# A change to a kernel

A Trainium2 kernel in raw Bass. Each change is traced through the code before it is run; then its result is given, and at the end why.

## The inputs

From the reference program:

~~~python
D_MODEL = 1024
BATCH = 1
SEQ = 1024
DEPTH = 1
CHUNK = 64
WINDOW = 128
WIN_CHUNKS = WINDOW // CHUNK
HEAD_DIM = 64
N_Q_HEADS = 8
N_KV_HEADS = 2
Q_PER_KV = N_Q_HEADS // N_KV_HEADS
ATTN_WIDTH = N_Q_HEADS * HEAD_DIM
KV_WIDTH = N_KV_HEADS * HEAD_DIM
ROPE_THETA = 10000.0
CONV_WIDTH = D_MODEL // 2
CONV_K = 3
D_FF = 2816
FFN_RES = 0.5
ALPHA = (2.0 * DEPTH) ** 0.25
BETA = (8.0 * DEPTH) ** -0.25
LN_EPS = 1e-5
N_COND = 9
MAX_OFFSET = 1 << 14
SPLIT_Q = ATTN_WIDTH
SPLIT_K = SPLIT_Q + KV_WIDTH
SPLIT_V = SPLIT_K + KV_WIDTH
SPLIT_CB = SPLIT_V + CONV_WIDTH
SPLIT_CC = SPLIT_CB + CONV_WIDTH
SPLIT_CX = SPLIT_CC + CONV_WIDTH
SPLIT_GA = SPLIT_CX + D_MODEL
IN_WIDTH = SPLIT_GA + D_MODEL
kernel_name = "hybrid_swa_shortconv_macaron_encoder"
~~~

The reference program's inputs, by name, type and shape:

~~~text
x: float32 [1, 1024, 1024]
c: float32 [1, 1024]
positions: int32 [1, 1024]
w_cond: float32 [1, 1024, 9216]
b_cond: float32 [1, 9216]
ffn1_w1: float32 [1, 1024, 2816]
ffn1_w3: float32 [1, 1024, 2816]
ffn1_w2: float32 [1, 2816, 1024]
ln1_g: float32 [1, 1024]
ln1_b: float32 [1, 1024]
w_in: float32 [1, 1024, 4352]
attn_sinks: float32 [1, 8]
conv_w: float32 [1, 3, 512]
w_branch_attn: float32 [1, 512, 1024]
w_branch_conv: float32 [1, 512, 1024]
w_out: float32 [1, 1024, 1024]
ln2_g: float32 [1, 1024]
ln2_b: float32 [1, 1024]
ffn2_w1: float32 [1, 1024, 2816]
ffn2_w3: float32 [1, 1024, 2816]
ffn2_w2: float32 [1, 2816, 1024]
ln3_g: float32 [1, 1024]
ln3_b: float32 [1, 1024]
~~~

## The kernel

This version passes the check below. Parts that the changes do not touch are left out, as marked.

~~~python
from contextlib import ExitStack
import concourse.bass as bass
from concourse import mybir
import numpy as np
F32 = mybir.dt.float32
F32R = mybir.dt.float32r
I32 = mybir.dt.int32
ALU = mybir.AluOpType
ACT = mybir.ActivationFunctionType
AX = mybir.AxisListType
P = 128
D = 1024
SEQ = 1024
HALF = SEQ // 2
KD = D // P
D_FF = 2816
FF_TILES = D_FF // P
CHUNK = 64
HEAD_DIM = 64
Q_HEADS = 8
Q_TILES = Q_HEADS * HEAD_DIM // P
CONV_WIDTH = D // 2
CONV_TILES = CONV_WIDTH // P
CONV_K = 3
N_COND = 9
# ... lines 26 to 32 left out
FF_STEPS = FF_TILES // 2
UP_FFN = 2 * FF_TILES
PROJ = 2 + Q_TILES + 3 * CONV_TILES
# ... lines 36 to 38 left out
HALF_STEP = 8
UPB_MIX = [UP_FFN + 4, UP_FFN + 4 + UP_MIX]
UPB_FFN2 = UP_FFN + 4 + 2 * UP_MIX
# ... lines 42 to 49 stand in the diff
PC_SIGN = PC_INV + 1
PC_ONE = PC_SIGN + 1
PC_EPS = PC_ONE + 1
PC_ALL = PC_EPS + 1
TWO_PI = 2.0 * np.pi
CW1 = 6.28125
CW2 = float(np.floor((TWO_PI - CW1) * 2.0 ** 19) / 2.0 ** 19)
# ... lines 57 to 63 stand in the diff
        at = [nc.sbuf_base + (-nc.sbuf_base) % 32]
        def place(name, shape, dt=F32, offset=None):
            size = 4 * int(np.prod(shape[1:]))
            if offset is None:
                offset = at[0]
                at[0] = offset + size + (-size) % 32
            return nc.alloc_sbuf_tensor_at(name, shape, dt, offset=offset), offset + size + (-size) % 32
        res, _ = place("res", [P, KD, SEQ])
        h_hi, _ = place("h_hi", [P, KD, SEQ], F32R)
        h_lo, _ = place("h_lo", [P, KD, SEQ], F32R)
        up_raw, _ = place("up_raw", [P, 2, KD, P])
        up_hi, _ = place("up_hi", [P, 2, KD, P], F32R)
        up_lo, _ = place("up_lo", [P, 2, KD, P], F32R)
        dn_raw, _ = place("dn_raw", [P, 2, D])
        dn_hi, _ = place("dn_hi", [P, 2, D], F32R)
        dn_lo, _ = place("dn_lo", [P, 2, D], F32R)
        tmp, _ = place("tmp", [P, 4, HALF])
        cos_t, _ = place("cos_t", [P, SEQ])
        sin_t, _ = place("sin_t", [P, SEQ])
        mean_m, _ = place("mean_m", [P, P])
        eye, _ = place("eye", [P, P])
# ... lines 85 to 91 stand in the diff
        ucarry, _ = place("ucarry", [P, CONV_TILES, CONV_K - 1])
        shared = at[0]
# ... lines 94 to 100 stand in the diff
        turns, o = place("turns", [P, SEQ], F32, o)
        attn_hi, o = place("attn_hi", [P, Q_TILES, HALF], F32R, shared)
        attn_lo, o = place("attn_lo", [P, Q_TILES, HALF], F32R, o)
        conv_hi, o = place("conv_hi", [P, CONV_TILES, HALF], F32R, o)
        conv_lo, o = place("conv_lo", [P, CONV_TILES, HALF], F32R, o)
        q_at = o
        qT, o = place("qT", [P, Q_TILES, HALF], F32, q_at)
        mg_hi, o2 = place("mg_hi", [P, 2, HALF], F32R, q_at)
        mg_lo, _ = place("mg_lo", [P, 2, HALF], F32R, o2)
        kT, o = place("kT", [P, CHUNK + HALF], F32, o)
        vT, o = place("vT", [P, CHUNK + HALF], F32, o)
        ln_at = o
        vband, o = place("vband", [P, HALF // CHUNK, P], F32, o)
        ubuf, o = place("ubuf", [P, CONV_K - 1 + HALF], F32, o)
        prob, o = place("prob", [P, 2, Q_TILES, P], F32, o)
        probT, o = place("probT", [P, 2, Q_TILES, P], F32, o)
        o2 = ln_at
        presum, o2 = place("presum", [P, 2, HALF], F32, o2)
        rstd, o2 = place("rstd", [P, HALF], F32, o2)
# ... lines 120 to 132 stand in the diff
        up_hi_done = sem("up_hi_done")
        up_lo_done = sem("up_lo_done")
        dn_hi_done = sem("dn_hi_done")
        dn_lo_done = sem("dn_lo_done")
        up_mm = sem("up_mm")
        dn_mm = sem("dn_mm")
        dn_acc = sem("dn_acc")
        gate_read = sem("gate_read")
        prod_done = sem("prod_done")
        g_hi_done = sem("g_hi_done")
# ... lines 143 to 149 stand in the diff
        trig_done = sem("trig_done")
        sin_ready = sem("sin_ready")
        ln_sum = sem("ln_sum")
# ... lines 153 to 160 left out
        pre_h = sem("pre_h")
        hhi_done = sem("hhi_done")
        h_ready = sem("h_ready")
# ... lines 164 to 191 left out
        DNB_MIX = [FF_TILES, FF_TILES + KD]
        DNB_FFN2 = FF_TILES + 2 * KD
        TL_MIX = [TL_FFN, TL_FFN + KD]
        TL_FFN2 = TL_FFN + 2 * KD
        GR_MIX = [TL_FFN, TL_FFN + 2 * KD]
        GR_FFN2 = TL_FFN + 4 * KD
        CH_MIX = [FF_STEPS, FF_STEPS + MIX_STEPS]
# ... lines 199 to 205 left out
        LEAD = 3
        PAIR_ORDER = [(0, k) for k in range(LEAD)]
        for k in range(KD):
            PAIR_ORDER += [(1, k)] + ([(0, k + LEAD)] if k + LEAD < KD else [])
        def halves(hf):
            return slice(hf * HALF, (hf + 1) * HALF)
        block = ctx.enter_context(nc.Block())
        @block.sync
        def _(sp):
            def load_up(u, slot, src):
                if not isinstance(u, int) or u >= 2:
                    sp.wait_ge(up_lo_done, u - 1)
                sp.dma_start(up_raw[:, slot, :, :].rearrange("p k f -> p (k f)"),
                             up_w[bass.ds(src, 1), :, :].rearrange("a p n -> (a p) n"))\
                    .then_inc(up_in[slot], 16)
            def load_down(d, slot, src):
                if not isinstance(d, int) or d >= 2:
                    sp.wait_ge(dn_lo_done, d - 1)
                sp.dma_start(dn_raw[:, slot, :],
                             down_w[bass.ds(src, 1), :, :].rearrange("a p n -> (a p) n"))\
                    .then_inc(dn_in[slot], 16)
            def load_cond(n, slot, v, k):
                if not isinstance(n, int) or n >= 4:
                    sp.wait_ge(crow_used, n - 3)
                sp.dma_start(crow[:, slot, :],
# ... lines 231 to 246 stand in the diff
                    load_up(c * 4 + ub, 0, c * 4 + sb)
                    load_up(c * 4 + (ub + 1), 1, c * 4 + (sb + 1))
                if cond:
                    for k in range(KD):
                        load_cond(c * KD + (KD + k), k % 4, c + 1, k)
                for s in range(2):
                    load_down(c * 2 + (db + s), s, c * 2 + (dsb + s))
                load_up(c * 4 + (ub + 2), 0, c * 4 + (sb + 2))
                load_up(c * 4 + (ub + 3), 1, c * 4 + (sb + 3))
# ... lines 256 to 261 left out
            LAST = FF_STEPS - 1
# ... lines 263 to 268 left out
            for hf in range(2):
                ub, db = UPB_MIX[hf], DNB_MIX[hf]
# ... lines 271 to 285 left out
            for hf in range(2):
                for k in range(KD):
                    sp.wait_ge(y_ready, hf * KD + k + 1)
                    sp.dma_start(out[:, k, halves(hf)], res[:, k, halves(hf)]).then_inc(stored, 16)
            sp.wait_ge(stored, 16 * 2 * KD)
        @block.gpsimd
        def _(pool):
# ... lines 293 to 338 left out
        def _(act):
            def split_up(u, slot, turn_of):
                act.wait_ge(up_in[slot], turn_of * 16 + 16)
                if not isinstance(u, int) or u >= 2:
                    act.wait_ge(up_mm, u - 1)
                act.activation(up_hi[:, slot, :, :], up_raw[:, slot, :, :], ACT.Copy)\
                    .then_inc(up_hi_done, 1)
# ... lines 346 to 352 left out
            def high_h(i, ks):
                for k in ks:
                    act.wait_ge(pre_h, i * KD + k + 1)
                    act.activation(h_hi[:, k, halves(i % 2)], ln_tmp[:, k % 4, :], ACT.Copy)\
                        .then_inc(hhi_done, 1)
# ... lines 358 to 379 left out
            def root(i):
                act.wait_ge(ln_sqmm, SQ_MM[i + 1])
                act.activation(rstd[:, :], ps[:, LN_BANKS[i][1], :], ACT.Sqrt,
                               bias=par[:, PC_EPS:PC_EPS + 1]).then_inc(ln_std, 1)
            def load_root_table():
                act.activation(root_warm[:, :], par[:, PC_ONE:PC_ONE + 1], ACT.Sqrt)
            def gate_tile(t, s, chunk, down, src_done, dst):
                act.wait_ge(prod_done, t + 1)
                if down and s == 0:
                    act.wait_ge(dn_mm, chunk * KD)
                act.activation(dst, src_done, ACT.Copy).then_inc(g_hi_done, 1)
            def ffn_step(c, ub, tb, cb, down):
                for s in range(2):
                    t = c * 2 + (tb + s)
                    split_up(c * 4 + (ub + 2 + 2 * s), 0, c * 2 + (ub // 2 + 1 + s))
                    if not isinstance(t, int) or t >= 1:
                        act.wait_ge(prod_done, t)
                    act.wait_ge(up_mm, c * 4 + (ub + 1 + 2 * s))
                    act.activation(tmp[:, 0:2, :], ps[:, 0:2, :], ACT.Silu).then_inc(gate_read, 1)
                    if s == 0:
                        split_up(c * 4 + (ub + 3), 1, c * 2 + (ub // 2 + 1))
                    gate_tile(t, s, c + cb, down, tmp[:, 2:4, :],
                              g_hi[:, s, :].rearrange("p (a t) -> p a t", a=2))
                    if s == 0:
                        split_down(c + cb)
                split_up(c * 4 + (ub + 5), 1, c * 2 + (ub // 2 + 2))
            def half_silu(u, t):
                act.wait_ge(prod_done, t)
                act.wait_ge(up_mm, u + 1)
                act.activation(tmp[:, 0, :], ps[:, 0, :], ACT.Silu).then_inc(gate_read, 1)
# ... lines 410 to 413 left out
            def last_step(u, t, chunk, i, more):
                for n in range(3):
# ... lines 416 to 418 left out
                    half_gate(n, t + n, chunk)
                    if n == 0:
                        split_down(chunk)
# ... lines 422 to 424 left out
                if more:
                    split(u + 8)
                root(i)
# ... lines 428 to 439 stand in the diff
            act.wait_ge(rope_steps, 15)
            act.activation(sin_t[:, :], ang[:, :], ACT.Sin).then_inc(trig_done, 1)
            LAST = FF_STEPS - 1
            with act.Fori(1, LAST) as c:
                ffn_step(c, 0, 0, 0, True)
            last_step(4 * LAST, 2 * LAST, LAST, 0, True)
            ln_high_h(0, range(KD), coef[:, C_H1S, :], coef[:, C_H1B, :])
            for hf in range(2):
                ub = UPB_MIX[hf]
                for p in range(PROJ):
# ... lines 450 to 468 left out
                    if 0 <= m < N_CH:
# ... lines 470 to 473 left out
                        for j in range(Q_TILES):
                            act.activation(prob[:, a % 2, j, :], ps[:, 4 + a % 2, j * P:(j + 1) * P],
                                           ACT.Exp, bias=small[:, a % 2, 1, j:j + 1], scale=SCALE,
                                           accum_out=small[:, a % 2, 3, j:j + 1])
# ... lines 478 to 488 left out
                mb, tb, cb = ub + PROJ, TL_MIX[hf], CH_MIX[hf]
# ... lines 490 to 550 left out
            def add_bias(i):
                for k in range(KD):
# ... lines 553 to 555 left out
                    act.activation(r, r, ACT.Identity, bias=par[:, b:b + 1]).then_inc(y_ready, 1)
# ... lines 557 to 561 left out
        def _(dve):
            def split_down(chunk):
                for s in range(2):
# ... lines 565 to 604 stand in the diff
            def ln_low_h(i, k):
                dve.wait_ge(hhi_done, (i + 2) * KD + k + 1)
                low_h(i, k).then_inc(h_ready, 1)
            def ln_input(i):
                dve.wait_ge(ln_rstd, i + 1)
                for k in range(KD + 2):
                    if k < KD:
                        r = res[:, k, halves(i % 2)]
                        dve.tensor_tensor(r, r, rstd[:, :], ALU.mult).then_inc(ln_normed, 1)
                    if k >= 2:
                        ln_low_h(i, k - 2)
            def scale_residual(i, scale, bias):
                for k in range(KD):
                    r = res[:, k, halves(i % 2)]
                    dve.wait_ge(pre_h, (i + 2) * KD + k + 1)
                    dve.tensor_scalar(r, r, scale[:, k:k + 1], bias[:, k:k + 1], ALU.mult,
                                      ALU.add).then_inc(r_scaled, 1)
            def centre(i, k):
                r = res[:, k, halves(i % 2)]
# ... lines 624 to 626 left out
                    .then_inc(ln_centred, 1)
            def inverse(i):
                dve.wait_ge(ln_std, i + 1)
# ... lines 630 to 642 stand in the diff
                    dve.wait_ge(up_mm, c * 4 + (ub + 2 + 2 * s))
                    if not isinstance(t, int) or t >= 1:
                        dve.wait_ge(g_ready, t)
                    dve.tensor_tensor(tmp[:, 2:4, :], tmp[:, 0:2, :], ps[:, 2:4, :], ALU.mult)\
                        .then_inc(prod_done, 1)
                    if down and s == 0:
                        if down == "half":
                            for m in range(KD):
                                add_half(m, 1, 4 + m % 4, dn_mm, (c + (cb - 1)) * KD, gate, dn_acc)
                        else:
                            add_down(c + (cb - 1), gate)
                    dve.wait_ge(g_hi_done, t + 1)
                    dve.tensor_tensor(g_lo[:, s, :].rearrange("p (a t) -> p a t", a=2),
                                      tmp[:, 2:4, :],
                                      g_hi[:, s, :].bitcast(F32).rearrange("p (a t) -> p a t", a=2),
                                      ALU.subtract).then_inc(g_ready, 1)
                    if s == 0:
                        split_down(c + cb)
            def half_product(u, t, g):
                dve.wait_ge(gate_read, g + 1)
                dve.wait_ge(up_mm, u + 2)
                dve.wait_ge(g_ready, t)
                dve.tensor_tensor(tmp[:, 2, :], tmp[:, 0, :], ps[:, 1, :], ALU.mult)\
                    .then_inc(prod_done, 1)
# ... lines 667 to 672 left out
            def add_down(chunk, gate):
                for m in range(KD):
                    dve.wait_ge(dn_mm, chunk * KD + (m + 1))
                    r = res[:, m, :].rearrange("p (a t) -> p a t", a=2)
                    b = 4 + 2 * (m % 2)
                    dve.scalar_tensor_tensor(out=r, in0=ps[:, b:b + 2, :], scalar=gate[:, m:m + 1],
                                             in1=r, op0=ALU.mult, op1=ALU.add).then_inc(dn_acc, 1)
            def add_half(m, hf, bank, mm, before, gate, acc):
                dve.wait_ge(mm, before + m + 1)
                r = res[:, m, halves(hf)]
                dve.scalar_tensor_tensor(out=r, in0=ps[:, bank, :], scalar=gate[:, m:m + 1], in1=r,
                                         op0=ALU.mult, op1=ALU.add).then_inc(acc, 1)
            def last_step(u, t, g, chunk, gate, halves_before, i, low):
# ... lines 686 to 697 left out
                half_low(3, t + 3)
                inverse(i)
# ... lines 700 to 720 stand in the diff
                dve.tensor_scalar(r, r, ALPHA, None, ALU.mult).then_inc(r_scaled, 1)
            dve.wait_ge(pos_in, 16)
            dve.tensor_copy(ang[:, :], pos_i[:, :]).then_inc(rope_steps, 1)
            dve.wait_ge(rope_steps, 1)
            dve.tensor_scalar(ang[:, :], ang[:, :], par[:, PC_INV:PC_INV + 1], None, ALU.mult)\
# ... lines 726 to 752 left out
            ffn_step(0, 0, 0, 0, 0, coef[:, C_G1, :], False)
            with dve.Fori(1, N_COND - 1) as c:
                ffn_step(c, 0, 0, 0, 0, coef[:, C_G1, :], True, cond=True)
            LAST = FF_STEPS - 1
            with dve.Fori(N_COND - 1, LAST) as c:
                ffn_step(c, 0, 0, 0, 0, coef[:, C_G1, :], True)
# ... lines 759 to 765 stand in the diff
                g = par[:, PC_LN + ln * KD:PC_LN + (ln + 1) * KD]
                b = par[:, PC_LN + (ln + 1) * KD:PC_LN + (ln + 2) * KD]
                dve.tensor_scalar(coef[:, one, :], mod[:, sc, :], 1.0, None, ALU.add)\
                    .then_inc(coef_done, 1)
                dve.wait_ge(coef_done, coefs + 1)
                dve.tensor_tensor(coef[:, hs, :], coef[:, one, :], g, ALU.mult)\
                    .then_inc(coef_done, 1)
                dve.tensor_tensor(coef[:, hb, :], coef[:, one, :], b, ALU.mult)\
                    .then_inc(coef_done, 1)
                dve.tensor_scalar(coef[:, rs, :], g, ALPHA, None, ALU.mult).then_inc(coef_done, 1)
                dve.tensor_scalar(coef[:, rb, :], b, ALPHA, None, ALU.mult).then_inc(coef_done, 1)
                dve.wait_ge(coef_done, coefs + 3)
                dve.tensor_tensor(coef[:, hb, :], coef[:, hb, :], mod[:, sh, :], ALU.add)\
                    .then_inc(coef_done, 1)
                coefs += 6
            dve.tensor_scalar(coef[:, C_G3, :], mod[:, 8, :], FFN_RES, None, ALU.mult)\
                .then_inc(coef_done, 1)
# ... lines 783 to 786 left out
            dve.wait_ge(coef_done, coefs)
# ... lines 788 to 792 left out
            for hf in range(2):
                ub = UPB_MIX[hf]
# ... lines 795 to 804 left out
                def add_rope(dst, slot, n, reads):
                    dve.wait_ge(dve_step, n)
                    dve.wait_ge(proj_read, reads)
                    dve.tensor_tensor(dst, dst, tmp[:, slot, :], ALU.add).then_inc(qkv_ready, 1)
# ... lines 809 to 923 left out
                mb, tb, gb, cb = ub + PROJ, TL_MIX[hf], GR_MIX[hf], CH_MIX[hf]
# ... lines 925 to 1002 left out
            def scale_output(i):
                dve.wait_ge(ln_rstd, i + 1)
                for k in range(KD):
                    r = res[:, k, halves(i % 2)]
                    g = PC_LN + 4 * KD + k
                    dve.scalar_tensor_tensor(out=r, in0=r, scalar=par[:, g:g + 1], in1=rstd[:, :],
                                             op0=ALU.mult, op1=ALU.mult).then_inc(ln_scaled, 1)
# ... lines 1010 to 1017 left out
        def _(pe):
            def passes(w_hi, w_lo, v_hi, v_lo):
                return ((w_hi, v_hi), (w_hi, v_lo), (w_lo, v_hi))
            def up_granule(u, slot, half_list, out_of, ks=range(KD), v_hi=h_hi, v_lo=h_lo,
                           last=True, tokens=None, ready=None, ready_at=None, k_of=None,
                           begin=0, end=KD - 1):
                for hf in half_list:
                    toks = halves(hf) if tokens is None else tokens
                    for k in ks:
                        if ready is not None:
                            pe.wait_ge(ready, ready_at(hf, k))
                        kv = k if k_of is None else k_of(k)
                        for n, (w, v) in enumerate(passes(up_hi, up_lo, v_hi, v_lo)):
                            mm = pe.matmul(out_of(hf), w[:, slot, k, :], v[:, kv, toks],
                                           start=(k == begin and n == 0),
# ... lines 1033 to 1041 stand in the diff
                    for n, (w, v) in enumerate(passes(up_hi, up_lo, h_hi, h_lo)):
                        if slot == 1 and k == 0 and n == 0:
                            pe.wait_ge(up_lo_done, u + 2)
                        mm = pe.matmul(ps[:, banks[slot], :], w[:, slot, k, :],
                                       v[:, k, halves(hf)], start=(k == 0 and n == 0),
                                       stop=(k == KD - 1 and n == 2))
                    if last and k == KD - 1:
                        mm.then_inc(up_mm, 1)
            def down_tile(m, half_list, out_of, v_hi, v_lo, toks_of):
                for hf in half_list:
                    for s in range(2):
                        for n, (w, v) in enumerate(passes(dn_hi, dn_lo, v_hi, v_lo)):
                            mm = pe.matmul(out_of(hf), w[:, s, m * P:(m + 1) * P],
# ... lines 1055 to 1076 stand in the diff
                    if s == 0:
                        pe.wait_ge(gate_read, g)
                    else:
                        pe.wait_ge(prod_done, t)
                    for k in range(KD):
                        up_granule(None, s, [n // 2], lambda hf: ps[:, s, :], ks=[k],
                                   ready=None if s else ready,
                                   ready_at=lambda hf, k: 5 * KD + k + 1, last=(k == KD - 1))
                        then(k)
            def half_down(m, hf, ss, bank, mm_sem):
                for s in ss:
                    for j, (w, v) in enumerate(passes(dn_hi, dn_lo, g_hi, g_lo)):
                        mm = pe.matmul(ps[:, bank, :], w[:, s, m * P:(m + 1) * P],
                                       v[:, s, halves(hf)], start=(s == 0 and j == 0),
                                       stop=(s == 1 and j == 2))
                if ss[-1] == 1:
                    mm.then_inc(mm_sem, 1)
            def first_half_down(chunk, t, halves_before):
                pe.wait_ge(dn_lo_done, chunk * 2 + 2)
                pe.wait_ge(g_ready, t + 2)
                pe.wait_ge(dn_acc, chunk * KD)
# ... lines 1098 to 1101 left out
            def last_step(u, t, g, chunk, more, halves_before, i):
# ... lines 1103 to 1112 left out
                for m in range(6):
                    if m == 4:
                        pe.wait_ge(prod_done, t + 4)
                    half_down(m, 1, (0,), LAST_BANKS[m], dn_mm)
                pe.wait_ge(g_ready, t + 4)
                for m in range(KD):
# ... lines 1119 to 1147 stand in the diff
                        for m in range(KD):
                            if m < 4:
                                pe.wait_ge(half_acc, KD + 5 + m)
                            else:
# ... lines 1152 to 1158 stand in the diff
                    pe.wait_ge(ln_centred, i * KD)
                pe.matmul(ps[:, LN_BANKS[i][0], :], mean_m[:, :], presum[:, i % 2, :], start=True,
                          stop=True).then_inc(ln_mean, 1)
            def mean_square(i, k):
                pe.wait_ge(ln_sq, i * KD + k + 1)
                if k == 0 and i > 0:
# ... lines 1165 to 1185 stand in the diff
                acc0 = CH_MIX[hf] * KD
                def project(hf, p):
                    u = UPB_MIX[hf] + p
                    pe.wait_ge(up_lo_done, u + 1)
                    if p >= 4:
                        pe.wait_ge(proj_read, hf * PROJ + p - 3)
                    elif hf == 1:
                        pe.wait_ge(prod_done, TL_MIX[1])
                    elif p == 2:
                        pe.wait_ge(ln_std, 1)
                    up_granule(u, u % 2, [hf], lambda h: ps[:, p % 4, :],
                               ready=h_ready if p == 0 else None,
                               ready_at=lambda h, k: (2 + h) * KD + k + 1)
                for p in range(PROJ):
                    m = p - ATT_FIRST
                    if p == 3:
                        pe.wait_ge(proj_read, hf * PROJ + 2)
                        pe.wait_ge(dn_acc, acc0)
                        for n in range(N_CH):
                            mm = pe.transpose(ps[:, 6 + n // 4, (n % 4) * P:(n % 4 + 1) * P],
                                              vT[:, n * CHUNK:n * CHUNK + P], eye[:, :])
                        mm.then_inc(vband_mm, 1)
                    if 0 <= m - LAG_V < N_CH:
# ... lines 1209 to 1214 left out
                        for g in range(2):
                            rows = slice(g * HEAD_DIM, (g + 1) * HEAD_DIM)
                            mm = pe.matmul(ps[rows, 7, 0:Q_TILES * CHUNK], vband[:, v, rows],
                                           probT[:, a % 2, :, rows], start=True, stop=True)
                        mm.then_inc(av_mm, 1)
                    if 0 <= m - LAG_T < N_CH:
# ... lines 1221 to 1225 left out
                        for j in range(Q_TILES):
                            mm = pe.transpose(ps[:, 6, j * P:(j + 1) * P], prob[:, a % 2, j, :],
                                              eye[:, :])
                        mm.then_inc(probT_mm, 1)
                    if 0 <= m < N_CH:
# ... lines 1231 to 1234 left out
                        for j in range(Q_TILES):
                            for g in range(2):
                                rows = slice(g * HEAD_DIM, (g + 1) * HEAD_DIM)
                                mm = pe.matmul(ps[rows, 4 + a % 2, j * P:(j + 1) * P],
                                               qT[rows, j, m * CHUNK:(m + 1) * CHUNK],
                                               kT[rows, m * CHUNK:m * CHUNK + P],
                                               start=True, stop=True)
                        mm.then_inc(score_mm, 1)
# ... lines 1243 to 1249 stand in the diff
                pe.wait_ge(proj_read, (hf + 1) * PROJ)
                def merge_down(chunk):
                    pe.wait_ge(dn_lo_done, chunk * 2 + 2)
                    pe.wait_ge(g_ready, chunk * 2 + (2 + TL_MIX[0] - 2 * CH_MIX[0]))
                    for m in range(KD):
                        pe.wait_ge(dn_acc, chunk * KD + (m - 3))
                        down_tile(m, [hf], lambda h: ps[:, 4 + m % 4, :], mg_hi, mg_lo,
                                  lambda h: slice(0, HALF))
                def merge_step(i, down):
                    for s in range(2):
                        t = i * 2 + (tb + s)
                        for b in range(2):
                            slot = (3 * s + b) % 2
                            pe.wait_ge(up_lo_done, i * 6 + (mb + 3 * s + b + 1))
                            pe.wait_ge(gate_read, i * 4 + (gb + 2 * s + b - 1))
# ... lines 1265 to 1267 left out
                        slot = (3 * s + 2) % 2
                        pe.wait_ge(up_lo_done, i * 6 + (mb + 3 * s + 3))
                        pe.wait_ge(prod_done, t)
# ... lines 1271 to 1296 left out
            up_granule(None, 0, [0], lambda hf: ps[:, 0, :], ready=h_ready,
                       ready_at=lambda hf, k: 4 * KD + k + 1)
# ... lines 1299 to 1323 left out
def kernel(**inputs):
# ... lines 1325 to 1329 left out
    def columns(v):
        return v.reshape(-1, P).T
# ... lines 1332 to 1340 left out
    up_w = np.concatenate([
        interleaved(tiles_of(w["ffn1_w1"]), tiles_of(w["ffn1_w3"])),
        tiles_of(kv_w), tiles_of(q_w[:, pair]),
        interleaved(tiles_of(gate_c), tiles_of(conv_x), tiles_of(gate_b)),
# ... lines 1345 to 1357 stand in the diff
           np.full((P, 1), LN_EPS, f32)], axis=1)
# ... lines 1359 to 1365 stand in the diff
    nc = bacc.Bacc("TRN2", target_bir_lowering=False, num_devices=1, dynamic_dma_scratch_size=1024)
    args = [nc.dram_tensor(n, v.shape, mybir.dt.from_np(v.dtype), kind="ExternalInput").ap()
            for n, v in arrays.items()]
    out = nc.dram_tensor("out_t", (P, KD, SEQ), F32, kind="ExternalOutput").ap()
    encoder_block(nc, *args, out)
    got = run_bass_kernel_spmd(nc, [arrays], core_ids=[0]).results[0]["out_t"]
    return got.transpose(2, 1, 0).reshape(1, SEQ, D)
~~~

## The check

Each version is built for the chip and then run in the instruction-level simulator with its race detector on. The run must end, and the outputs must be finite and agree with the reference within bounds. A version can fail by a data race, a semaphore race, a deadlock, NaN or inf, wrong values, a read of memory that it has not written, or a refusal by the build. The simulator fills memory that was never written with NaN and refuses most reads of bytes that still belong to an earlier tile.

## Change 1, to the kernel above

~~~diff
--- before.py
+++ after.py
@@ -42,8 +42,7 @@
 UP_TOTAL = UPB_FFN2 + UP_FFN + 8
 TL_FFN = FF_TILES + 2
 PC_BCOND = 0
-PC_C = PC_BCOND + N_COND * KD
-PC_LN = PC_C + KD
+PC_LN = PC_BCOND + N_COND * KD
 PC_CONV = PC_LN + 6 * KD
 PC_SINK = PC_CONV + CONV_K * CONV_TILES
 PC_INV = PC_SINK + Q_TILES
@@ -57,7 +56,7 @@
 CW3 = float(np.float32(TWO_PI - CW1 - CW2))
 ROUND = float(1.5 * 2.0 ** 23)
 PI_BELOW = float(np.nextafter(np.float32(np.pi), np.float32(0)))
-def encoder_block(nc, x, pos, table, mean_w, w_cond, up_w, down_w, out):
+def encoder_block(nc, x, c_row, pos, table, mean_w, w_cond, up_w, down_w, out):
     with ExitStack() as ctx:
         def sem(name):
             return ctx.enter_context(nc.semaphore(name))
@@ -85,7 +84,6 @@
         par, _ = place("par", [P, PC_ALL])
         mod, _ = place("mod", [P, N_COND, KD])
         coef, _ = place("coef", [P, 16, KD])
-        cs, _ = place("cs", [P, KD])
         negsink, _ = place("negsink", [P, Q_TILES])
         small, _ = place("small", [P, 2, 6, Q_TILES])
         root_warm, _ = place("root_warm", [P, 1])
@@ -94,7 +92,7 @@
         g_hi, o = place("g_hi", [P, 2, SEQ], F32R, shared)
         g_lo, o = place("g_lo", [P, 2, SEQ], F32R, o)
         crow, o = place("crow", [P, 4, D], F32, o)
-        cacc, o = place("cacc", [P, D], F32, o)
+        silu_c, o = place("silu_c", [P, D], F32, o)
         pos_i, o = place("pos_i", [P, SEQ], I32, o)
         ang, o = place("ang", [P, SEQ], F32, o)
         turn, o = place("turn", [P, SEQ], F32, o)
@@ -120,13 +118,15 @@
         ln_tmp, o2 = place("ln_tmp", [P, 4, HALF], F32, o2)
         assert max(o, o2) <= nc.sbuf_usable_end
         ps = ctx.enter_context(nc.psum_tensor("ps", [P, 8, 512], F32))
-        (C_SC0, C_H1S, C_H1B, C_R1S, C_R1B, C_H2S, C_H2B, C_R2S, C_R2B, C_G1, C_G3, C_ONE2,
-         C_ONE3) = range(13)
+        (C_SH0, C_SC0, C_H1S, C_H1B, C_R1S, C_R1B, C_H2S, C_H2B, C_R2S, C_R2B, C_G1, C_G3, C_ONE2,
+         C_ONE3, C_BASE, _) = range(16)
         def col(v, k):
             return v[:, k:k + 1]
         tables_in = sem("tables_in")
         pos_in = sem("pos_in")
-        x_in = [sem("x_in0"), sem("x_in1"), sem("x_in2")]
+        c_in = sem("c_in")
+        x_in = [sem(f"x_in{i}") for i in range(4)]
+        x2_in = [sem("x2_in0"), sem("x2_in1")]
         up_in = [sem("up_in0"), sem("up_in1")]
         dn_in = [sem("dn_in0"), sem("dn_in1")]
         crow_in = [sem(f"crow_in{i}") for i in range(4)]
@@ -143,7 +143,6 @@
         g_ready = sem("g_ready")
         cs_ready = sem("cs_ready")
         crow_used = sem("crow_used")
-        mod_sum = sem("mod_sum")
         mod_ready = sem("mod_ready")
         coef_done = sem("coef_done")
         rope_steps = sem("rope_steps")
@@ -231,16 +230,18 @@
                              w_cond[bass.ds(v, 1), k, :, :].rearrange("a p n -> (a p) n"))\
                     .then_inc(crow_in[slot], 16)
             sp.dma_start(par[:, :], table).then_inc(tables_in, 16)
+            sp.dma_start(silu_c[:, :], c_row.to_broadcast([P, D])).then_inc(c_in, 16)
+            for k in range(KD):
+                load_cond(2 * k, 2 * k % 4, 1, k)
+                load_cond(2 * k + 1, (2 * k + 1) % 4, 0, k)
+                sp.dma_start(res[:, k, 0:HALF], x[:, k, 0:HALF]).then_inc(x_in[k % 4], 16)
+                if k < 2:
+                    load_up(k, k, k)
+            for n in range(2):
+                tiles = slice(n * KD // 2, (n + 1) * KD // 2)
+                sp.dma_start(res[:, tiles, HALF:SEQ], x[:, tiles, HALF:SEQ]).then_inc(x2_in[n], 16)
             sp.dma_start(mean_m[:, :], mean_w[0]).then_inc(tables_in, 16)
             sp.dma_start(eye[:, :], mean_w[1]).then_inc(tables_in, 16)
-            for n in range(2 * KD):
-                if n == 3 * KD // 2:
-                    load_up(0, 0, 0)
-                load_cond(n, n % 4, 1 - n // KD, n % KD)
-            sp.dma_start(res[:, 0:KD // 2, 0:HALF], x[:, 0:KD // 2, 0:HALF]).then_inc(x_in[0], 16)
-            load_up(1, 1, 1)
-            sp.dma_start(res[:, KD // 2:, 0:HALF], x[:, KD // 2:, 0:HALF]).then_inc(x_in[1], 16)
-            sp.dma_start(res[:, :, HALF:SEQ], x[:, :, HALF:SEQ]).then_inc(x_in[2], 16)
             sp.dma_start(pos_i[:, :], pos.to_broadcast([P, SEQ])).then_inc(pos_in, 16)
             def ffn_step(c, ub, sb, db, dsb, cond=False, first=False):
                 if not first:
@@ -428,12 +429,14 @@
                 if more:
                     split(u + 9)
                 half_gate(3, t + 3, chunk)
+            act.wait_ge(c_in, 16)
+            act.activation(silu_c[:, :], silu_c[:, :], ACT.Silu).then_inc(cs_ready, 1)
+            split_up(0, 0, 0)
+            high_h(0, range(0, 1))
+            split_up(1, 1, 0)
+            high_h(0, range(1, KD))
+            high_h(1, range(KD))
             act.wait_ge(tables_in, 48)
-            act.activation(cs[:, :], par[:, PC_C:PC_C + KD], ACT.Silu).then_inc(cs_ready, 1)
-            split_up(0, 0, 0)
-            split_up(1, 1, 0)
-            for i in range(2):
-                high_h(i, range(KD))
             ffn_step(0, 0, 0, 0, False)
             act.wait_ge(rope_steps, 9)
             act.activation(cos_t[:, :], turn[:, :], ACT.Sin).then_inc(trig_done, 1)
@@ -565,40 +568,33 @@
                     dve.wait_ge(dn_hi_done, chunk * 2 + (s + 1))
                     dve.tensor_tensor(dn_lo[:, s, :], dn_raw[:, s, :], dn_hi[:, s, :].bitcast(F32),
                                       ALU.subtract).then_inc(dn_lo_done, 1)
-            def cond_rows(n, slot, turn_of, k, vectors):
+            def cond_block(slot, turn_of, v, k):
                 dve.wait_ge(crow_in[slot], turn_of * 16 + 16)
-                if k == 0:
-                    if not isinstance(vectors, int) or vectors >= 1:
-                        dve.wait_ge(mod_sum, vectors)
-                    dve.tensor_scalar(cacc[:, :], crow[:, slot, :], cs[:, 0:1], None, ALU.mult)\
-                        .then_inc(crow_used, 1)
-                else:
-                    dve.wait_ge(crow_used, n)
-                    dve.scalar_tensor_tensor(out=cacc[:, :], in0=crow[:, slot, :],
-                                             scalar=cs[:, k:k + 1], in1=cacc[:, :], op0=ALU.mult,
-                                             op1=ALU.add).then_inc(crow_used, 1)
-            def cond_vector(v, vectors):
-                dve.wait_ge(mod_sum, vectors + 1)
-                dve.tensor_tensor(mod[:, bass.ds(v, 1), :].rearrange("p a k -> p (a k)"),
-                                  ps[:, 6, 0:KD], par[:, bass.ds(v * KD + PC_BCOND, KD)], ALU.add)\
+                dve.scalar_tensor_tensor(
+                    out=crow[:, slot, :], in0=crow[:, slot, :], scalar=1.0, in1=silu_c[:, :],
+                    op0=ALU.mult, op1=ALU.mult,
+                    accum_out=mod[:, bass.ds(v, 1), k:k + 1].rearrange("p a k -> p (a k)"))\
+                    .then_inc(crow_used, 1)
+            def cond_vector(v):
+                for k in range(KD):
+                    cond_block(k % 4, v * 2 + k // 4, v, k)
+                dve.wait_ge(crow_used, v * KD + KD)
+                row = mod[:, bass.ds(v, 1), :].rearrange("p a k -> p (a k)")
+                dve.tensor_tensor(row, row, par[:, bass.ds(v * KD + PC_BCOND, KD)], ALU.add)\
                     .then_inc(mod_ready, 1)
-            def block_input(i, pre, post):
-                for k in range(KD + 1):
-                    if k < KD:
-                        if i or k >= 4:
-                            dve.wait_ge(h_ready, i * KD + k - 3)
-                        pre(k).then_inc(pre_h, 1)
-                    if k >= 1:
-                        dve.wait_ge(hhi_done, i * KD + k)
-                        post(k - 1).then_inc(h_ready, 1)
-            def first_input(hf):
-                def pre(k):
-                    if hf or k % 4 == 0:
-                        dve.wait_ge(x_in[2 if hf else k // 4], 16)
-                    return dve.tensor_scalar(ln_tmp[:, k % 4, :], res[:, k, halves(hf)],
-                                             coef[:, C_SC0, k:k + 1], mod[:, 0, k:k + 1],
-                                             ALU.mult, ALU.add)
-                block_input(hf, pre, lambda k: low_h(hf, k))
+            def first_pre(hf, k):
+                if hf == 0:
+                    dve.wait_ge(x_in[k % 4], 16 * (k // 4) + 16)
+                elif k % 4 == 0:
+                    dve.wait_ge(x2_in[k // 4], 16)
+                if hf or k >= 4:
+                    dve.wait_ge(h_ready, hf * KD + k - 3)
+                dve.tensor_scalar(ln_tmp[:, k % 4, :], res[:, k, halves(hf)],
+                                  coef[:, C_SC0, k:k + 1], coef[:, C_SH0, k:k + 1],
+                                  ALU.mult, ALU.add).then_inc(pre_h, 1)
+            def first_low(hf, k):
+                dve.wait_ge(hhi_done, hf * KD + k + 1)
+                low_h(hf, k).then_inc(h_ready, 1)
             def low_h(i, k):
                 return dve.tensor_tensor(h_lo[:, k, halves(i % 2)], ln_tmp[:, k % 4, :],
                                          h_hi[:, k, halves(i % 2)].bitcast(F32), ALU.subtract)
@@ -630,13 +626,11 @@
                 dve.reciprocal(rstd[:, :], rstd[:, :]).then_inc(ln_rstd, 1)
             def ffn_step(c, tb, gb, ub, cb, gate, down, cond=False):
                 if cond:
-                    for k in range(KD):
-                        cond_rows(c * KD + (KD + k), k % 4, c * 2 + (2 + k // 4), k, c + 1)
-                    cond_vector(c + 1, c + 1)
-                    dve.wait_ge(mod_ready, c + 2)
+                    cond_vector(c + 1)
+                    dve.wait_ge(mod_ready, c)
                     dve.tensor_scalar(coef[:, C_G1, :], mod[:, 2, :], FFN_RES, None, ALU.mult)\
                         .then_inc(coef_done, 1)
-                    dve.wait_ge(coef_done, c + 1)
+                    dve.wait_ge(coef_done, c + (2 + KD - 1))
                 for s in range(2):
                     t = c * 2 + (tb + s)
                     dve.wait_ge(gate_read, c * 2 + (gb + s + 1))
@@ -700,21 +694,33 @@
                 for m in range(KD):
                     add_half(m, 1, LAST_BANKS[m % 6], dn_mm, chunk * KD, gate, dn_acc)
                     low(m)
-            dve.wait_ge(tables_in, 48)
+            dve.wait_ge(tables_in, 16)
             dve.tensor_scalar(negsink[:, :], par[:, PC_SINK:PC_SINK + Q_TILES], -1.0, None,
                               ALU.mult).then_inc(dve_step, 1)
             steps = 1
+            dve.tensor_copy(coef[:, C_BASE, :], par[:, PC_BCOND:PC_BCOND + KD])\
+                .then_inc(coef_done, 1)
+            dve.tensor_scalar(coef[:, C_BASE + 1, :], par[:, PC_BCOND + KD:PC_BCOND + 2 * KD], 1.0,
+                              None, ALU.add).then_inc(coef_done, 1)
+            dve.wait_ge(coef_done, 2)
             dve.wait_ge(cs_ready, 1)
-            for n in range(2 * KD):
-                cond_rows(n, n % 4, n // 4, n % KD, n // KD)
-                if n % KD == KD - 1:
-                    cond_vector(1 - n // KD, n // KD)
-            dve.wait_ge(mod_ready, 2)
-            dve.tensor_scalar(coef[:, C_SC0, :], mod[:, 1, :], 1.0, None, ALU.add)\
-                .then_inc(coef_done, 1)
-            dve.wait_ge(coef_done, 1)
-            for hf in range(2):
-                first_input(hf)
+            for k in range(KD):
+                cond_block(2 * k % 4, k // 2, 1, k)
+                if k > 0:
+                    first_low(0, k - 1)
+                cond_block((2 * k + 1) % 4, k // 2, 0, k)
+                dve.wait_ge(crow_used, 2 * k + 2)
+                dve.tensor_tensor(coef[:, C_SH0:C_SC0 + 1, k:k + 1], mod[:, 0:2, k:k + 1],
+                                  coef[:, C_BASE:C_BASE + 2, k:k + 1], ALU.add)\
+                    .then_inc(coef_done, 1)
+                dve.wait_ge(coef_done, 3 + k)
+                first_pre(0, k)
+            first_low(0, KD - 1)
+            for k in range(KD + 1):
+                if k < KD:
+                    first_pre(1, k)
+                if k >= 1:
+                    first_low(1, k - 1)
             for n in range(2 * KD):
                 dve.wait_ge(hhi_done, n + 1)
                 r = res[:, n % KD, halves(n // KD)]
@@ -759,7 +765,7 @@
             dve.wait_ge(trig_done, 2)
             dve.tensor_scalar(sin_t[:, :], sin_t[:, :], par[:, PC_SIGN:PC_SIGN + 1], None, ALU.mult)\
                 .then_inc(sin_ready, 1)
-            coefs = N_COND - 1
+            coefs = 2 + KD + N_COND - 2
             rows = ((4, 3, 0, C_ONE2, C_H1S, C_H1B, C_R1S, C_R1B),
                     (7, 6, 2, C_ONE3, C_H2S, C_H2B, C_R2S, C_R2B))
             for sc, sh, ln, one, hs, hb, rs, rb in rows:
@@ -1033,9 +1039,9 @@
                                            stop=(k == end and n == 2))
                 if last:
                     mm.then_inc(up_mm, 1)
-            def up_pair(u, hf, banks, ready_from, last):
+            def up_pair(u, hf, banks, ready_from, order, last=False):
                 waited = -1
-                for slot, k in PAIR_ORDER:
+                for slot, k in order:
                     if k > waited:
                         pe.wait_ge(h_ready, ready_from + k + 1)
                         waited = k
@@ -1055,22 +1061,14 @@
                                            v[:, s, toks_of(hf)], start=(s == 0 and n == 0),
                                            stop=(s == 1 and n == 2))
                 mm.then_inc(dn_mm, 1)
-            def ffn_down(chunk, more, vectors=None):
+            def ffn_down(chunk, more):
                 pe.wait_ge(dn_lo_done, chunk * 2 + 2)
                 pe.wait_ge(g_ready, chunk * 2 + (2 + more))
                 for m in range(KD):
                     if not isinstance(chunk, int) or chunk > 0 or m >= 2:
                         pe.wait_ge(dn_acc, chunk * KD + (m - 1))
-                    if m == 1 and vectors is not None:
-                        pe.wait_ge(mod_ready, vectors)
                     down_tile(m, range(2), lambda hf: ps[:, 4 + 2 * (m % 2) + hf, :], g_hi, g_lo,
                               halves)
-            def cond_sum(vectors):
-                pe.wait_ge(crow_used, vectors * KD + KD)
-                for j in range(KD):
-                    mm = pe.matmul(ps[:, 6, j:j + 1], cacc[:, j * P:(j + 1) * P],
-                                   par[:, PC_ONE:PC_ONE + 1], start=True, stop=True)
-                mm.then_inc(mod_sum, 1)
             def half_up(u, n, t, g, w3_then=lambda k: None, w1_then=lambda k: None, ready=None):
                 for s, then in ((0, w1_then), (1, w3_then)):
                     pe.wait_ge(up_lo_done, u + s + 1)
@@ -1119,29 +1117,24 @@
                     if m >= 6:
                         pe.wait_ge(dn_acc, chunk * KD + m - 5)
                     half_down(m, 1, (1,) if m < 6 else (0, 1), LAST_BANKS[m % 6], dn_mm)
-            def ffn_step(c, ub, tb, gb, cb, down, more=0, cond=False, begun=False):
+            def ffn_step(c, ub, tb, gb, cb, down, more=0):
                 for s in range(2):
                     t = c * 2 + (tb + s)
-                    todo = [1] if begun and s == 0 else [0, 1]
+                    if isinstance(c, int) and c == 0 and s == 0:
+                        up_pair(0, 0, (0, 2), 0, [(s, k) for k in range(KD) for s in range(2)])
+                        up_pair(0, 1, (1, 3), KD, PAIR_ORDER, True)
+                        continue
                     pe.wait_ge(up_lo_done, c * 4 + (ub + 2 * s + 1))
-                    if 0 in todo:
-                        pe.wait_ge(gate_read, c * 2 + (gb + s))
+                    pe.wait_ge(gate_read, c * 2 + (gb + s))
                     if down == "half" and s == 0:
                         up_granule(None, 0, [0], lambda hf: ps[:, hf, :], last=False)
                         pe.wait_ge(prod_done, t)
-                        todo = [1]
-                    up_granule(None, 0, todo, lambda hf: ps[:, hf, :],
-                               ready=h_ready if begun and s == 0 else None,
-                               ready_at=lambda hf, k: hf * KD + k + 1)
-                    todo = [1] if begun and s == 0 else [0, 1]
+                        up_granule(None, 0, [1], lambda hf: ps[:, hf, :])
+                    else:
+                        up_granule(None, 0, range(2), lambda hf: ps[:, hf, :])
                     pe.wait_ge(up_lo_done, c * 4 + (ub + 2 * s + 2))
-                    if 0 in todo:
-                        pe.wait_ge(prod_done, t)
-                    up_granule(None, 1, todo, lambda hf: ps[:, 2 + hf, :])
-                    if s == 0 and cond:
-                        if not isinstance(c, int) or c > 1:
-                            pe.wait_ge(dn_acc, (c - 1) * KD)
-                        cond_sum(c + 1)
+                    pe.wait_ge(prod_done, t)
+                    up_granule(None, 1, range(2), lambda hf: ps[:, 2 + hf, :])
                     if s == 0 and down == "half":
                         chunk = c + (cb - 1)
                         pe.wait_ge(g_ready, TL_FFN2 + 4)
@@ -1152,7 +1145,7 @@
                                 pe.wait_ge(dn_acc, chunk * KD + m - 3)
                             half_down(m, 1, (0, 1), 4 + m % 4, dn_mm)
                     elif s == 0 and down:
-                        ffn_down(c + (cb - 1), more, c + 2 if cond else None)
+                        ffn_down(c + (cb - 1), more)
             def mean(i):
                 pe.wait_ge(ln_sum, i + 1)
                 if i == 5:
@@ -1165,21 +1158,13 @@
                     pe.wait_ge(ln_std, i)
                 pe.matmul(ps[:, LN_BANKS[i][1], :], mean_m[:, :], ln_tmp[:, k % 4, :],
                           start=(k == 0), stop=(k == KD - 1)).then_inc(ln_sqmm, 1)
+            pe.wait_ge(up_lo_done, 1)
+            ffn_step(0, 0, 0, 0, 0, False)
+            LAST = FF_STEPS - 1
+            ffn_step(1, 0, 0, 0, 0, True)
+            with pe.Fori(2, LAST) as c:
+                ffn_step(c, 0, 0, 0, 0, True)
             pe.wait_ge(tables_in, 48)
-            for vectors in range(2):
-                if vectors:
-                    pe.wait_ge(mod_ready, vectors)
-                cond_sum(vectors)
-            pe.wait_ge(mod_ready, 2)
-            pe.wait_ge(up_lo_done, 1)
-            up_pair(0, 0, (0, 2), 0, False)
-            ffn_step(0, 0, 0, 0, 0, False, begun=True)
-            LAST = FF_STEPS - 1
-            ffn_step(1, 0, 0, 0, 0, True, cond=True)
-            with pe.Fori(2, N_COND - 1) as c:
-                ffn_step(c, 0, 0, 0, 0, True, cond=True)
-            with pe.Fori(N_COND - 1, LAST) as c:
-                ffn_step(c, 0, 0, 0, 0, True)
             last_step(4 * LAST, 2 * LAST, 2 * LAST, LAST, 0, 0, 0)
             for hf in range(2):
                 ub = UPB_MIX[hf]
@@ -1243,7 +1228,7 @@
                     if p == 0 and hf == 0:
                         pe.wait_ge(up_lo_done, ub + 1)
                         pe.wait_ge(dn_acc, acc0)
-                        up_pair(ub, 0, (0, 1), 2 * KD, True)
+                        up_pair(ub, 0, (0, 1), 2 * KD, PAIR_ORDER, True)
                     elif p > hf ^ 1:
                         project(hf, p)
                 mb, tb, gb, cb = ub + PROJ, TL_MIX[hf], GR_MIX[hf], CH_MIX[hf]
@@ -1345,13 +1330,13 @@
         interleaved(tiles_of(merge_c), tiles_of(merge_a), branches),
         interleaved(tiles_of(w["ffn2_w1"]), tiles_of(w["ffn2_w3"]))])
     down_w = np.concatenate([w["ffn1_w2"], w["w_out"], w["ffn2_w2"]]).reshape(-1, P, D)
-    w_cond = w["w_cond"].reshape(KD, P, N_COND, D).transpose(2, 0, 1, 3)
+    w_cond = w["w_cond"].T.reshape(N_COND, KD, P, D)
     sinks = np.repeat(w["attn_sinks"].reshape(2, Q_TILES), HEAD_DIM, axis=0)
     half = HEAD_DIM // 2
     freq = (ROPE_THETA ** (-np.arange(half) / half)).astype(f32)
     sign = np.where(np.arange(P) % HEAD_DIM < half, 1.0, -1.0)
     table = np.concatenate(
-        [columns(w["b_cond"]), columns(a["c"][0])]
+        [columns(w["b_cond"])]
         + [columns(w[n]) for n in ("ln1_g", "ln1_b", "ln2_g", "ln2_b", "ln3_g", "ln3_b")]
         + [columns(w["conv_w"]), sinks, np.tile(freq, P // half)[:, None],
            sign[:, None].astype(f32), np.ones((P, 1), f32),
@@ -1359,7 +1344,7 @@
     mean_w = np.stack([np.full((P, P), 1.0 / D, f32), np.eye(P, dtype=f32)])
     arrays = {
         "x_t": a["x"][0].T.reshape(KD, P, SEQ).transpose(1, 0, 2),
-        "positions": a["positions"], "table": table, "mean_w": mean_w, "w_cond": w_cond,
+        "c": a["c"].reshape(1, D), "positions": a["positions"], "table": table, "mean_w": mean_w, "w_cond": w_cond,
         "up_w": up_w, "down_w": down_w,
     }
     arrays = {n: np.ascontiguousarray(v) for n, v in arrays.items()}
~~~

### Trace

1. The diff in order.
   - PC_C goes, so PC_LN moves down by KD, and the `par` table loses its c columns.
   - `c_row` is a new argument; `cs` goes; `cacc` becomes `silu_c` at the same place and size.
   - Coef rows are renumbered to 0..15. New semaphores are `c_in`, four `x_in` and two `x2_in`; `mod_sum` goes.
   - SP interleaves condition loads, x tiles and up loads; mean_m and eye come later.
   - ACT does Silu on `silu_c`, and its 48 wait moves later.
   - DVE computes modulation by accumulating dot products (`cond_block`), with new counts for crow_used, mod_ready and coef_done.
   - PE loses `cond_sum`; `up_pair` gains an order; step 0 is special.
   - The host changes the layout of w_cond.

2. Is the dot product laid out correctly? `w["w_cond"].T.reshape(N_COND, KD, P, D)` gives row (v,k,p) over d. `cond_block` multiplies by `silu_c`, the row c broadcast to all partitions, and accumulates into `mod[:, v, k]`. That is output column v*D + k*P + p, matching `columns(w["b_cond"])` at v*KD+k. The scale row uses C_BASE+1 = bias+1 and the shift row uses C_BASE = bias. Rows 0 and 1 of coef are C_SH0 and C_SC0, and they take mod rows 0 and 1. Coef has 16 rows and C_BASE is 14, so 15 fits. The values agree.

3. Do the crow slots hold? Load n waits `crow_used, n - 3` from n=4, so slot n%4 is free once block n-4 has completed. n=0 (v=1,k=0) uses slot 0 and n=1 (v=0,k=0) slot 1. On DVE, k=0 reads slots 0 and 1 at 16, and k=7 reads slots 14%4=2 and 3 at turn 3, value 64. Each slot then has 4 loads. In the loop, c=1 gives v=2, turn 4, value 80: the fifth load. c=7 gives v=8, turns 16 and 17, and SP's load number reaches 71. `crow_used, v * KD + KD` is 24 at v=2 (16 earlier plus 8). These waits are exact.

4. Could a wait on a shared DMA semaphore be met by the wrong DMA? `x_in[0]` serves k=0 and k=4. The k=4 transfer follows load_cond(8) and load_cond(9), and the latter waits crow_used 6, reached by the second block of k=2. DVE issues that after first_pre(0,0) has passed its wait at 16. For k=7, load 15 waits 12, the second block of k=5, after first_pre(0,3). For tables_in, DVE waits 16 while mean_m and eye also increment it. They are issued after load_cond(15), which needs crow_used 12, so DVE is already past that wait. The chain closes both.

5. Does the start-up order deadlock? ACT does Silu, split_up(0), high_h(0,0), split_up(1), then high_h(0,1..7). SP's up load 1 follows condition loads 2 and 3, which wait on nothing. DVE's first_low(0,0) needs hhi_done 1, which needs only pre_h 1 and up load 0. Later, first_pre(0,4) waits h_ready 1, issued at k=1. At k=7 it needs h_ready 4, issued at k=4. Progress holds.

6. PE step 0: the first pair walks (0,0),(1,0),(0,1)... in banks 0 and 2, with `pe.wait_ge(up_lo_done, u + 2)` at slot 1. The second walks PAIR_ORDER in banks 1 and 3 with last=True, giving up_mm two increments, as the two full granules would. h_ready is awaited at 1..8 and then 9..16. Tile s=1 waits gate_read 1 and prod_done 1. Bank 6 has no cond sums any more, so losing the mod_ready waits there is harmless. The FFN2 calls of ffn_step are left out, so whether one passes integer c=0 cannot be seen.

7. mod_ready: cond_vector is now called only from the loop. c=1 produces mod_ready 1 and the wait is `mod_ready, c` = 1. c=7 produces 7. Exact. mod row 2 is written at c=1 with its bias, and C_G1 reads it after that wait.

8. coef_done: the two base writes give 2. The eight sums give 10, and `coef_done, 3 + k` is exact at k=0 (3) and k=7 (10). At c=1, C_G1 is written with an increment to 11. The wait after it is `dve.wait_ge(coef_done, c + (2 + KD - 1))` = 1 + 9 = 10, already met before the write. At c=2 the write makes 12 and the wait asks for 11. At c=7 it is 17 against 16. Is the constant meant for another count? `coefs = 2 + KD + N_COND - 2` = 17 after c=7, which agrees with 10 + 7. The loop wait is one short on every trip. Before the change the wait was c+1 with one earlier increment, so exact.

9. Does anything else order the C_G1 write before its reader? The reader is add_down(c-1) in the same step, `scalar=gate[:, m:m + 1]`, with gate = coef[:, C_G1, :]. After the write, DVE waits gate_read 2c+1, up_mm and g_ready t. ACT's Silu for tile t waits prod_done t, from the previous tile; g_ready t is also the previous tile's. The product is issued next. add_down waits dn_mm chunk*KD+1; PE's ffn_down there waits dn_lo_done, g_ready and earlier dn_acc, and the up granule before it waits prod_done t. None depends on anything DVE completes after the C_G1 write. The first wait that would cover it, g_hi_done t+1, stands after add_down.

10. Does queue order close it? The Vector page says that the drain does not make a same-engine read after write safe, and names a [P,1] scalar operand read stale without a semaphore. It also measured that one intervening Vector op removed the staleness, and the product is such an op. So the number may well be right at m=0, but that is a timing observation and no semaphore order. The kernel otherwise puts a completion wait on such Vector dependencies, for instance `dve.wait_ge(coef_done, coefs + 1)`. The write and the scalar read at c=1 are therefore unordered for a detector that follows semaphores.

11. Remaining places. `silu_c` is written by its DMA, then by ACT after c_in 16, and read after cs_ready 1. The res second halves come under x2_in before first_pre(1,k). PE reads mean_m after tables_in 48, ahead of last_step. All have their waits.

12. Weighing: layout, slots, DMA counts and PE step 0 hold. The fault found is the coef_done wait, one short, leaving the C_G1 write and the add_down scalar read of the first cond step with no order. It arises on every schedule and would be met at c=1. Finite values would probably still be right, so the forecast is a data race; the remaining doubt is whether the intervening Vector op counts as order.

Verdict before the run: it fails with a data race (chance of passing: 22 in 100).

### Result

The version failed with a data race.

~~~text
RaceCondition: Single-core race (core 0)
READ(coef_65) without proper synchronization with prior op WRITE(coef_65) which is DVE instruction #106, but this READ is only synchronized with DVE instructions through #105.
Prior Instruction I-2460 : DVE TensorScalarPtr wait:S[mod_ready]>=R[DVE_DVE___fori_2370_i_snap_2373] out=[dt.float32@coef_65_set+80:[[128, 128], [1, 8]]] in=[dt.float32@mod_64_set+16:[[72, 128], [1, 8]], 0.5] op0=AluOpType.mult reverse0=False op1=AluOpType.bypass reverse1=False apply_transpose=False is_tensor_scalar_addr=False is_scalar_tensor_tensor=False is_tensor_tensor_scan=False negate_second_output=False  update:S[coef_done]++1
Current Instruction I-2483 : DVE TensorScalarPtr wait:S[dn_mm]>=R[DVE_tmp_2480] out=[dt.float32@res_49_set:[[8192, 128], [1, 1024]]] in=[dt.float32@ps_set+2048:[[4096, 128], [1, 1024]], dt.float32@coef_65_set+80:[[128, 128], [1, 1]], dt.float32@res_49_set:[[8192, 128], [1, 1024]]] op0=AluOpType.mult reverse0=False op1=AluOpType.add reverse1=False apply_transpose=False is_tensor_scalar_addr=False is_scalar_tensor_tensor=True is_tensor_tensor_scan=False negate_second_output=False  update:S[dn_acc]++1
~~~

## Trying a fix

Steps 8 and 9 found this fault: the write of `coef_65` (I-2460, DVE #106) is the `C_G1` row, and the read (I-2483), covered through #105, is the gate scalar in `add_down`. The wait must count its own write: `c + (2 + KD)`, 11 at c=1.

~~~diff
--- before.py
+++ after.py
@@ -631,5 +631,5 @@
                     dve.tensor_scalar(coef[:, C_G1, :], mod[:, 2, :], FFN_RES, None, ALU.mult)\
                         .then_inc(coef_done, 1)
-                    dve.wait_ge(coef_done, c + (2 + KD - 1))
+                    dve.wait_ge(coef_done, c + (2 + KD))
                 for s in range(2):
                     t = c * 2 + (tb + s)
~~~

Ten increments precede the loop and each condition trip adds one, so the wait asks for 11 at c=1 and 17 at c=7, exactly what has been issued. It cannot deadlock, since the counted write stands before it, and it agrees with `coefs` at 17. The remaining risk is a later fault that the race hid, for instance an FFN2 call of `ffn_step` with integer c=0 in the left-out PE lines; that seems unlikely. Chance of passing: 92 in 100.

The patched version passed the check.

The run confirms that waiting for the trip's own `coef_done` increment clears the race, and the check met no further fault; the patched version was not run on a chip. The patch cures the fault and takes back no part of the change. The wait could also stand just before `add_down`. The forecast's FFN2 call with integer c=0 was a guess at left-out lines; no failure showed from it.

## Why change 1 failed

The deciding rule is that on the Vector engine a same-engine read after write needs a completion wait or an explicit drain. The skill page on the Vector engine names scalar operands read stale without a semaphore, but also measured that one intervening Vector op removes the staleness. The product into `tmp[:, 2:4, :]` always stands between, so on a chip the values are likely right and mainly the checker objects; not run. Before the change, `c + 1` counted the write.

The trace in hindsight. The forecast was right, and by the real cause: step 8 decided it.

Step 9 is false in "The first wait that would cover it, g_hi_done t+1, stands after add_down". Inside `add_down`, m=2 waits on a `dn_mm` count that PE gives only after `dn_acc` reaches chunk*KD+1, which already covers the write. The reads at m=0 and m=1 stay uncovered, so the finding holds.

The result settles the doubt of steps 10 and 12: the checker does not take the intervening product as order. Step 6 left FFN2's `ffn_step` calls open as left out; the patched version shows no failure there in the simulator.

To carry over. When a change adds increments ahead of a loop on a shared semaphore, add up the count just after the loop's own write and check that the wait between that write and its first read asks for that count. A wait one short can be met without that write and does not by itself order a later read of it, on the same engine too.
